# A change to a kernel

A Trainium2 kernel in Tile for eight cores. Each change is traced through the code before it is run; then its result is given, and at the end why.

## The inputs

From the reference program:

~~~python
D_MODEL = 1024
BATCH = 1
SEQ = 256
DEPTH = 2
N_MIXERS = 2
N_SSD_LAYERS = (DEPTH + 1) // 2
N_HGRN_LAYERS = DEPTH // 2
NORM_EPS = 1e-6
SSD_EXPAND = 2
SSD_D_INNER = SSD_EXPAND * D_MODEL
SSD_HEAD_DIM = 64
SSD_N_HEADS = SSD_D_INNER // SSD_HEAD_DIM
SSD_N_GROUPS = 4
SSD_HEADS_PER_GROUP = SSD_N_HEADS // SSD_N_GROUPS
SSD_D_STATE = 128
SSD_CONV_WIDTH = 4
SSD_CONV_DIM = SSD_D_INNER + 2 * SSD_N_GROUPS * SSD_D_STATE
SSD_IN_DIM = SSD_D_INNER + SSD_CONV_DIM + SSD_N_HEADS
SSD_NORM_GROUP = SSD_D_INNER // SSD_N_GROUPS
SSD_CHUNK = 128
HGRN_EXPAND = 128
HGRN_N_HEADS = D_MODEL // HGRN_EXPAND
HGRN_K_DIM = HGRN_EXPAND
HGRN_V_DIM = D_MODEL // HGRN_N_HEADS
HGRN_FORGET_DIM = HGRN_N_HEADS * HGRN_K_DIM
HGRN_IN_DIM = 2 * HGRN_FORGET_DIM + 2 * D_MODEL
HGRN_CHUNK = 64
PEER_N_KEYS = 128
PEER_N_EXPERTS = PEER_N_KEYS * PEER_N_KEYS
PEER_N_HEADS = 8
PEER_D_QUERY = 256
PEER_D_HALF = PEER_D_QUERY // 2
PEER_TOPK = 16
PEER_TOKEN_BLOCK = 128
~~~

The reference program's inputs, by name, type and shape, before any split over the cores:

~~~text
x: bfloat16 [1, 256, 1024]
mix_norm_g: bfloat16 [2, 1024]
ffn_norm_g: bfloat16 [2, 1024]
final_norm_g: bfloat16 [1024]
ssd_w_in: bfloat16 [1, 1024, 5152]
ssd_conv_w: bfloat16 [1, 4, 3072]
ssd_conv_b: bfloat16 [1, 3072]
ssd_dt_bias: bfloat16 [1, 32]
ssd_a_log: bfloat16 [1, 32]
ssd_d_skip: bfloat16 [1, 32]
ssd_norm_g: bfloat16 [1, 2048]
ssd_w_out: bfloat16 [1, 2048, 1024]
hgrn_w_in: bfloat16 [1, 1024, 4096]
hgrn_lb_logits: bfloat16 [2, 1024]
hgrn_norm_g: bfloat16 [1, 128]
hgrn_w_out: bfloat16 [1, 1024, 1024]
peer_w_query: bfloat16 [2, 1024, 2048]
peer_sub_keys: bfloat16 [2, 8, 2, 128, 128]
peer_u: bfloat16 [2, 16384, 1024]
peer_v: bfloat16 [2, 16384, 1024]
~~~

## The kernel

This version passes the check below. Parts that the changes do not touch are left out, as marked.

~~~python
# ... lines 1 to 10 stand in the diff
F32 = mybir.dt.float32
U32 = mybir.dt.uint32
HF = mybir.dt.float16
OP = mybir.AluOpType
AF = mybir.ActivationFunctionType
AX = mybir.AxisListType
# ... lines 17 to 22 stand in the diff
        "peer_v": (None, C8, None),
        "peer_w_query": (None, None, C8),
# ... lines 25 to 32 left out
def _consts():
    p = np.arange(128)
    ident = np.eye(128)
# ... lines 36 to 38 left out
    iota = np.repeat(np.arange(128), NT)[None, :].repeat(128, 0)
    j = np.arange(32)
    masks = []
    for m in (16, 8, 4, 2, 1):
        same = (j[:, None] // (2 * m)) == (j[None, :] // (2 * m))
        masks.append(same & (j[:, None] % (2 * m) < m) & (j[None, :] % (2 * m) >= m))
    masks.append(j[:, None] == j[None, :])
# ... lines 46 to 62 stand in the diff
        cdram = nc.inline_tensor(cnp, name="consts")
        NCST = cnp.shape[1]
        cst = pp.tile([128, NCST], BF, name="cst")
# ... lines 66 to 74 stand in the diff
        ones = cst[:, 256:384]
        bigm = cst[:, 384:512]
        iota = cst[:, 512 : 512 + 128 * NT]
        mo = 512 + 128 * NT
# ... lines 79 to 85 stand in the diff
        ridx = {}
        def addrows(key, src, n):
            nonlocal r0
            S.dma_start(out=rows[r0 : r0 + n, :], in_=src)
# ... lines 90 to 105 left out
        addrows("lb", ins["hgrn_lb_logits"][:, :], 2)
        addrows("hng", ins["hgrn_norm_g"][:, :], 1)
# ... lines 108 to 113 stand in the diff
        hT = pp.tile([128, 8, 256], HF, name="hT")
        xres = pp.tile([128, 256], F32, name="xres")
        cols = pp.tile([128, 128], F32, name="cols")
        Mw = [pp.tile([128, 8, 256], HF, name=f"M{l}") for l in range(2)]
        Uraw = lambda: pp.tile([128, 8, 1024], BF, name="Uraw", tag="Uraw", bufs=2)
        UT = pp.tile([128, 8, 2048], BF, name="UT")
# ... lines 120 to 125 left out
        def rsqrt_from(ps_ap, out_ap, tmp_ap, n):
            S.activation(tmp_ap, ps_ap, AF.Ln, bias=epsc[:], scale=1.0 / n)
            S.activation(out_ap, tmp_ap, AF.Exp, scale=-0.5)
        def ag_x(dst, src):
            tile_mesh_allgather_device(tc, dst, src, "R p f -> S p R f", replica_groups=RG)
# ... lines 131 to 138 left out
            t = pp.tile([128, 16, 1024], BF, name="Vw", tag="Vw", bufs=1)
# ... lines 140 to 168 left out
        def make_ut(l, half, raw):
            for t in range(8):
                p = bank("t", [128, 1024], BF)
                for i in range(8):
                    PE.transpose(p[:, i * 128 : i * 128 + 128], raw[:, i, t * 128 : t * 128 + 128], ident)
                dst = UT[:, t, half * 1024 : half * 1024 + 1024]
                g = col("ffn", l * 8 + t)
                if t % 2 == 0:
# ... lines 177 to 183 stand in the diff
            gs = pid // 2
            SY.dma_start(out=w[:, :, 768:772], in_=wsrc(pid * 4 + 5120, 4))
            SY.dma_start(out=w[:, :, 512:640], in_=wsrc(gs * 128 + 4096, 128))
            SY.dma_start(out=w[:, :, 640:768], in_=wsrc(gs * 128 + 4608, 128))
            SY.dma_start(out=w[:, :, 256:512], in_=wsrc(pid * 256 + 2048, 256))
            SY.dma_start(out=w[:, :, 0:256], in_=wsrc(pid * 256, 256))
# ... lines 190 to 205 left out
            rn = sp.tile([128, 2], F32, name="rn")
# ... lines 207 to 237 left out
            for t in range(2):
                G.tensor_scalar(diagD[:, t, :], ident, dcol[:, t : t + 1], None, OP.mult)
# ... lines 240 to 246 stand in the diff
            u_ = sp.tile([128, 2, 4], F32, name="u_")
            V.tensor_tensor(
                u_[:],
                pdt[:, 0:8].rearrange("p (t h) -> p t h", t=2),
                dcf[:, 0:1, :].to_broadcast([128, 2, 4]),
                OP.add,
            )
            ab = sp.tile([128, 2, 4], F32, name="ab")
# ... lines 255 to 258 left out
            V.scalar_tensor_tensor(dt[:], u_[:], 0.0, ab[:], OP.max, OP.add)
            dA = sp.tile([128, 2, 4], F32, name="dA")
            V.scalar_tensor_tensor(
                dA[:], dt[:], -1.0, av[:].unsqueeze(1).to_broadcast([128, 2, 4]), OP.mult, OP.mult
            )
# ... lines 264 to 270 stand in the diff
                mm(pac[:, 4:8], ones, hl[:, 0, z, :], z == 0, False)
            for z in range(2):
                mm(pac[:, 4:8], tri, hl[:, 1, z, :], False, z == 1)
            nacs = sp.tile([128, 8], F32, name="nacs")
            V.tensor_scalar(nacs[:], pac[:, 0:8], -1.0, None, OP.mult)
            hb = sp.tile([128, 2, 2, 4, 128], BF, name="hb", tag="sB")
            G.tensor_copy(
                hb[:].rearrange("p a b c d -> p (a b c) d"),
                hl[:].rearrange("p a b c -> p (a b c)").unsqueeze(2).to_broadcast([128, 16, 128]),
# ... lines 280 to 286 stand in the diff
                    mm(p[:, 128:256], hb[:, 1, z, h, :], tri, False, False)
                mm(p[:, 0:128], ident, bigm, False, True)
                for z in range(2):
                    mm(p[:, 256:384], hb[:, 0, z, h, :], ones, z == 0, False)
                for z in range(2):
                    mm(p[:, 256:384], hb[:, 1, z, h, :], tri, False, False)
                mm(p[:, 256:384], ident, bigm, False, True)
                S.activation(dec[:, h, 0:256], p[:, 0:256], AF.Exp, bias=nacs[:, h : h + 1])
                S.activation(dec[:, h, 256:384], p[:, 256:384], AF.Exp, bias=nacs[:, 4 + h : 5 + h])
            xraw = sp.tile([128, 4, 260], HF, name="xraw")
            V.memset(xraw[:, :, 0:3], 0.0)
# ... lines 298 to 317 stand in the diff
            V.tensor_copy(cbt[:], p[:, 0:384])
            V.tensor_tensor(dec[:], dec[:], cbt[:].unsqueeze(1).to_broadcast([128, 4, 384]), OP.mult)
            p = bank("t", [128, 1024], HF)
            for t in range(2):
                for u in range(2):
                    PE.transpose(p[:, (t * 2 + u) * 128 : (t * 2 + u) * 128 + 128], xbc[:, u, t * 128 : t * 128 + 128], identh[:])
            xdt = sp.tile([128, 8, 64], HF, name="xdt")
            V.tensor_tensor(
                xdt[:],
                p[:, 0:512].rearrange("p (a e) -> p a e", e=64),
                dt[:].rearrange("p t h -> p (t h)").unsqueeze(2).to_broadcast([128, 8, 64]),
                OP.mult,
# ... lines 330 to 336 stand in the diff
                    po = p[hh * 64 : hh * 64 + 64, :]
                    mm(po[:, 0:256], xdt[:, h, :], dec[:, h, 0:256], False, False, skip_group_check=True)
                    mm(po[:, 128:256], xdt[:, 4 + h, :], dec[:, h, 256:384], False, hh == 1, skip_group_check=True)
                V.tensor_tensor(yg[:, u, :], p[:, 0:256], zs[:, u, :], OP.mult)
            yall = sp.tile([128, 8, 2, 256], HF, name="yall")
            tile_mesh_allgather_device(
# ... lines 343 to 345 left out
                "R p f -> S p R f",
                replica_groups=RG,
            )
# ... lines 349 to 362 stand in the diff
                        mm(po[:, gg, :], wos[:, g * 4 + q, :], yall[:, g * 2 + q // 2, q % 2, :], q == 0, q == 3)
                    for q in range(4):
                        mm(p[:, gg, :], ones, ysq[:, g * 2 + q // 2, q % 2, :], q == 0, q == 3)
                sl2 = slice(g2 * 2, g2 * 2 + 2)
                rsqrt_from(p[:], rg[:, sl2], rg[:, sl2], 512)
                V.tensor_tensor(og[:, sl2], po[:], rg[:, sl2], OP.mult)
            V.tensor_tensor(og[:, 0:2], og[:, 0:2], og[:, 2:4], OP.add)
            V.tensor_tensor(og[:, 0], og[:, 0], og[:, 1], OP.add)
            V.tensor_tensor(xres[:], xres[:], og[:, 0], OP.add)
# ... lines 372 to 473 stand in the diff
                        AF.Exp,
                        bias=nb[:, t : t + 1],
# ... lines 476 to 551 stand in the diff
            SY.dma_start(out=who[:], in_=ins["hgrn_w_out"][0].rearrange("(t p) c -> p t c", p=128))
            for q in range(4):
                SY.dma_start(
# ... lines 555 to 562 stand in the diff
            lb = sp.tile([128, 2], F32, name="lb")
            ld = sp.tile([128, 2], F32, name="ld")
            V.tensor_tensor(ld[:, 0:1], col("lb", 0), col("lb", 1), OP.subtract)
            V.tensor_tensor(ld[:, 1:2], col("lb", 1), col("lb", 0), OP.subtract)
# ... lines 567 to 576 stand in the diff
                mm(pf[:, 256:512], whs[:, d, 0:128], hT[:, d, :], d == 0, d == 7)
            sg = sp.tile([128, 256], F32, name="sg")
            S.activation(sg[:], pf[:, 0:256], AF.Exp, scale=-1.0)
            V.tensor_scalar(sg[:], sg[:], 1.0, None, OP.add)
            V.reciprocal(sg[:], sg[:])
# ... lines 582 to 585 left out
            G.memset(one_f[:], 1.0)
            V.tensor_tensor_scan(b[:], one_f[:], lf[:], 0.0, OP.mult, OP.add)
            kk = sp.tile([128, 256], HF, name="kk")
            nlb = sp.tile([128, 1], F32, name="nlb")
            V.tensor_scalar(nlb[:], lb[:, 1:2], -1.0, None, OP.mult)
# ... lines 591 to 603 stand in the diff
            S.activation(gg[:], pg[:, 0:256], AF.Exp, scale=-1.0)
            V.tensor_scalar(gg[:], gg[:], 1.0, None, OP.add)
            V.reciprocal(gg[:], gg[:])
            gs_ = sp.tile([128, 256], F32, name="gs_")
            V.scalar_tensor_tensor(gs_[:], pg[:, 0:256], col("hng"), gg[:], OP.mult, OP.mult)
# ... lines 609 to 619 left out
            QE = sp.tile([128, 9, 256], HF, name="QE")
            KE = sp.tile([128, 9, 256], HF, name="KE")
            for a, z in ((0, 3), (3, 8)):
                S.activation(E[:, a:z], D[:, a:z], AF.Exp)
                V.tensor_tensor(QE[:, a:z], E[:, a:z], qq[:].unsqueeze(1).to_broadcast([128, z - a, 256]), OP.mult)
# ... lines 625 to 631 stand in the diff
                mm(p128[0:64, 128 + c * 64 : 192 + c * 64], KE[:, 1, o : o + 64], QE[:, 1, o + 64 : o + 128], True, True)
# ... lines 633 to 642 left out
            S.copy(attT[:, 1, :], p128[:, 0:128])
            a02 = attT[:, 0:3:2, :]
            V.tensor_copy(a02[0:64, :, 64:128], p128[0:64, 128:256].rearrange("p (c l) -> p c l", c=2))
            for k in range(2):
                S.copy(
# ... lines 648 to 654 stand in the diff
                    for lv in range(6):
                        lh = KE[:, 3 + lv, o : o + 32] if lv < 5 else kk[:, o : o + 32]
                        rh = QE[:, 3 + lv, o : o + 32] if lv < 5 else qq[:, o : o + 32]
                        mm(pd[kb * 32 : kb * 32 + 32, c, lv, :], lh, rh, True, True)
            md = sp.tile([128, 2, 6, 32], BF, name="md")
            V.tensor_tensor(
# ... lines 661 to 663 left out
                OP.mult,
            )
            m2 = sp.tile([128, 2, 3, 32], BF, name="m2")
            V.tensor_tensor(m2[:], md[:, :, 0:3, :], md[:, :, 3:6, :], OP.add)
            V.tensor_tensor(m2[:, :, 0, :], m2[:, :, 0, :], m2[:, :, 1, :], OP.add)
# ... lines 669 to 675 stand in the diff
            S.activation(osq[:], po[:, 0:256], AF.Square)
            mm(po[:, 256:512], ones, osq[:], True, True)
            orr = sp.tile([128, 256], F32, name="orr")
            rsqrt_from(po[:, 256:512], orr[:], orr[:], 128)
            V.tensor_tensor(orr[:], orr[:], gs_[:], OP.mult)
            yh = sp.tile([128, 256], HF, name="yh")
# ... lines 682 to 688 stand in the diff
            wq1, sk1 = load_q(1, sp)
            make_m(1, wq1, sk1, sp)
            make_ut(1, 0, nxt["u"][0])
            make_ut(1, 1, nxt["u"][1])
# ... lines 693 to 712 stand in the diff
~~~

## The check

Each version is built for the chip and then run in the instruction-level simulator with its race detector on. The run must end, and the outputs must be finite and agree with the reference within bounds. A version can fail by a data race, a semaphore race, a deadlock, NaN or inf, wrong values, a read of memory that it has not written, or a refusal by the build. The simulator fills memory that was never written with NaN and refuses most reads of bytes that still belong to an earlier tile. Tile gives a tile its slot at its first write; tiles of one tag take their slots in the order in which the code first writes them, while other ready work may be reordered; a deadlock over slots is found when the kernel is built.

## Change 1, to the kernel above

~~~diff
--- before.py
+++ after.py
@@ -1,10 +1,10 @@
+from contextlib import contextmanager
 import numpy as np
 import ml_dtypes
 from concourse import bass, mybir
 from concourse.kernels.custom_comms.mesh import (
     tile_mesh_allgather_device,
     tile_mesh_alltoall_device,
-    tile_mesh_reducescatter_device,
 )
 RG = [list(range(8))]
 BF = mybir.dt.bfloat16
@@ -17,6 +17,8 @@
 C8 = ("core_a", "core_b", "hbm")
 EPS = 1e-6
 NT = 8
+BLK = ((0, 2, 16), (2, 2, 5), (4, 12, 3))
+NC_ = sum(na * w for _, na, w in BLK)
 def input_shard_spec():
     return {
         "peer_u": (None, C8, None),
@@ -46,17 +48,23 @@
     mk = np.stack(masks, 1).reshape(32, 192).astype(np.float64)
     mk = np.tile(mk, (4, 1))
     i16 = np.tile(np.arange(16), 16)[None, :].repeat(128, 0)
-    return np.concatenate([c, iota, mk, i16], 1).astype(ml_dtypes.bfloat16)
+    kc = np.arange(128)[None, :].repeat(128, 0)
+    cc = np.concatenate([(a0 + np.arange(na * w) // w) * 16 + np.arange(na * w) % w for a0, na, w in BLK])
+    cc = cc[None, :].repeat(128, 0)
+    return np.concatenate([c, iota, mk, i16, kc, cc], 1).astype(ml_dtypes.bfloat16)
 def kernel(tc, ins, outs):
     nc = tc.nc
     V, S, G, PE, SY = nc.vector, nc.scalar, nc.gpsimd, nc.tensor, nc.sync
     out = outs[0]
-    with (
-        tc.sbuf_pool(name="pers", bufs=1) as pp,
-        tc.psum_pool(name="ps", bufs=1) as psp,
-    ):
-        def bank(tag, shape, dt=F32, bufs=2):
-            return psp.tile(shape, dt, name="ps_" + tag, tag=tag, bufs=bufs)
+    with tc.sbuf_pool(name="pers", bufs=1) as pp:
+        psum = {}
+        @contextmanager
+        def stage(name, **bufs):
+            with tc.sbuf_pool(name=name, bufs=1) as sp_, tc.psum_pool(name="ps_" + name, bufs=1) as q:
+                psum["pool"], psum["bufs"] = q, bufs
+                yield sp_
+        def bank(tag, shape, dt=F32):
+            return psum["pool"].tile(shape, dt, name="ps_" + tag, tag=tag, bufs=psum["bufs"][tag])
         def mm(o, l, r, start, stop, **k):
             PE.matmul(o, lhsT=l, rhs=r, start=start, stop=stop, **k)
         cnp = _consts()
@@ -66,9 +74,6 @@
         pid = SY.partition_id()
         x = ins["x"]
         wi = ins["ssd_w_in"]
-        xn = pp.tile([128, 2, 1024], BF, name="xn")
-        SY.dma_start(out=xn[:], in_=x[0].rearrange("(t p) d -> p t d", p=128))
-        SY.dma_start(out=cst[:], in_=cdram[:])
         ident = cst[:, 0:128]
         tri = cst[:, 128:256]
         triones = cst[:, 128:384]
@@ -79,7 +84,6 @@
         mask6 = cst[:, mo : mo + 192]
         iota16 = cst[:, mo + 192 : mo + 448]
         identh = pp.tile([128, 128], HF, name="identh")
-        V.tensor_copy(identh[:], ident)
         rows = pp.tile([128, 128], BF, name="rows")
         V.memset(rows[:], 0.0)
         r0 = 0
@@ -108,6 +112,11 @@
         dtb = pp.tile([128, 3, 4], BF, name="dtb")
         for q, nm in enumerate(("ssd_dt_bias", "ssd_a_log", "ssd_d_skip")):
             S.dma_start(out=dtb[:, q, :], in_=ins[nm][:, :].to_broadcast([128, 4]))
+        xb = pp.tile([128, 256], HF, name="xb")
+        xall = pp.tile([128, 8, 256], HF, name="xall")
+        xah = [pp.tile([128, 8, 128], HF, name=f"xah{t}") for t in range(2)]
+        kcode = pp.tile([128, 128], U32, name="kcode")
+        ccode = pp.tile([128, NC_], U32, name="ccode")
         epsc = pp.tile([128, 1], F32, name="epsc")
         V.memset(epsc[:], EPS)
         xs_sl = pp.tile([128, 2, 128], BF, name="xs_sl")
@@ -177,7 +186,13 @@
                     V.tensor_scalar(dst, p[:], g, None, OP.mult)
                 else:
                     S.activation(dst, p[:], AF.Copy, scale=g)
-        with tc.sbuf_pool(name="ssd", bufs=1) as sp:
+        with stage("ssd", t=2, m=4, u=2) as sp:
+            xn = sp.tile([128, 2, 1024], BF, name="xn", tag="ysq")
+            SY.dma_start(out=xn[:], in_=x[0].rearrange("(t p) d -> p t d", p=128))
+            SY.dma_start(out=cst[:], in_=cdram[:])
+            V.tensor_copy(identh[:], ident)
+            V.tensor_copy(kcode[:], cst[:, mo + 448 : mo + 576])
+            V.tensor_copy(ccode[:], cst[:, mo + 576 : mo + 576 + NC_])
             w = sp.tile([128, 8, 772], BF, name="wssd")
             def wsrc(off, n):
                 return wi[0, :, bass.ds(off, n)].rearrange("(t p) c -> p t c", p=128)
@@ -240,7 +255,7 @@
             for u in range(4):
                 for k in range(4):
                     G.tensor_scalar(diagW[:, u, k, :], ident, col(("cw", u), k), None, OP.mult)
-            pdt = bank("m", [128, 512], bufs=4)
+            pdt = bank("m", [128, 512])
             for t in range(2):
                 for d in range(8):
                     mm(pdt[:, t * 4 : t * 4 + 4], hT[:, d, t * 128 : t * 128 + 128], w[:, d, 768:772], d == 0, d == 7)
@@ -264,7 +279,7 @@
             hl = sp.tile([128, 2, 2, 4], BF, name="hl")
             V.tensor_copy(hl[:, :, 0, :], dA[:])
             V.tensor_tensor(hl[:, :, 1, :], dA[:], hl[:, :, 0, :], OP.subtract)
-            pac = bank("m", [128, 512], bufs=4)
+            pac = bank("m", [128, 512])
             for z in range(2):
                 mm(pac[:, 0:4], tri, hl[:, 0, z, :], z == 0, z == 1)
             for z in range(2):
@@ -280,7 +295,7 @@
             )
             dec = sp.tile([128, 4, 384], HF, name="dec")
             for h in range(4):
-                p = bank("m", [128, 512], bufs=4)
+                p = bank("m", [128, 512])
                 for z in range(2):
                     mm(p[:, 0:256], hb[:, 0, z, h, :], triones, z == 0, False)
                 for z in range(2):
@@ -298,20 +313,20 @@
             xbc = sp.tile([128, 4, 256], HF, name="xbc")
             woff = (256, 384, 512, 640)
             for u in (2, 3, 0, 1):
-                p = bank("m", [128, 512], bufs=4)
+                p = bank("m", [128, 512])
                 for d in range(8):
                     mm(p[:, 0:256], w[:, d, woff[u] : woff[u] + 128], hT[:, d, :], d == 0, d == 7)
                 V.tensor_copy(xraw[:, u, 3:259], p[:, 0:256])
                 for k in range(4):
                     mm(p[:, 256:512], diagW[:, u, k, :], xraw[:, u, k : k + 256], k == 0, k == 3)
                 S.activation(xbc[:, u, :], p[:, 256:512], AF.Silu, bias=col(("cb", u)))
-            pz = bank("m", [128, 2, 256], bufs=4)
+            pz = bank("m", [128, 2, 256])
             for u in range(2):
                 for d in range(8):
                     mm(pz[:, u, :], w[:, d, u * 128 : u * 128 + 128], hT[:, d, :], d == 0, d == 7)
             zs = sp.tile([128, 2, 256], HF, name="zs")
             S.activation(zs[:], pz[:], AF.Silu)
-            p = bank("m", [128, 512], bufs=4)
+            p = bank("m", [128, 512])
             mm(p[:, 0:256], xbc[:, 2, 0:128], xbc[:, 3, :], True, True)
             mm(p[:, 256:384], xbc[:, 2, 128:256], xbc[:, 3, 128:256], True, True)
             cbt = sp.tile([128, 384], HF, name="cbt")
@@ -330,7 +345,7 @@
             )
             yg = sp.tile([128, 2, 256], HF, name="yg")
             for u in range(2):
-                p = bank("m", [128, 512], bufs=4)
+                p = bank("m", [128, 512])
                 mm(p[:, 0:256], diagD[:, u, :], xbc[:, u, :], True, False, skip_group_check=True)
                 for hh in range(2):
                     h = u * 2 + hh
@@ -349,14 +364,14 @@
             wos = sp.tile([128, 16, 128], HF, name="wos")
             for t in range(16):
                 G.tensor_scalar(wos[:, t, :], wo[:, t, :], col("sng", t), None, OP.mult)
-            ysq = sp.tile([128, 8, 2, 256], BF, name="ysq")
+            ysq = sp.tile([128, 8, 2, 256], BF, name="ysq", tag="ysq")
             rg = sp.tile([128, 4, 256], F32, name="rg", tag="sA")
             og = sp.tile([128, 4, 256], F32, name="og", tag="sB")
             for g2 in range(2):
                 sl = slice(g2 * 4, g2 * 4 + 4)
                 V.tensor_tensor(ysq[:, sl], yall[:, sl], yall[:, sl], OP.mult)
-                p = bank("m", [128, 2, 256], bufs=4)
-                po = bank("m", [128, 2, 256], bufs=4)
+                p = bank("m", [128, 2, 256])
+                po = bank("m", [128, 2, 256])
                 for gg in range(2):
                     g = g2 * 2 + gg
                     for q in range(4):
@@ -372,102 +387,105 @@
             make_m(0, wq0, sk0, sp)
             make_ut(0, 0, u0a)
             make_ut(0, 1, u0b)
-        def norm_h(xp, need_h=True):
-            xb = xp.tile([128, 256], HF, name="xb", tag="xb")
-            V.tensor_copy(xb[:], xres[:])
-            xall = xp.tile([128, 8, 256], HF, name="xall", tag="xall")
-            ag_x(xall[:], xb[:])
-            xsq = xp.tile([128, 8, 256], BF, name="xsq", tag="xsq")
-            V.tensor_tensor(xsq[:, 0:4], xall[:, 0:4], xall[:, 0:4], OP.mult)
-            S.activation(xsq[:, 4:8], xall[:, 4:8], AF.Square)
-            return xall, xsq
-        def bcast_r(xp, xsq):
-            p = bank("m", [128, 512], bufs=4)
-            for d in range(8):
-                mm(p[:, 0:256], ones, xsq[:, d, :], d == 0, d == 7)
+        ENG = mybir.EngineType
+        def bcast_r(xp, parts):
+            p = bank("t", [128, 512])
+            for xs_, n0, nn in parts:
+                for d in range(8):
+                    mm(p[:, n0 : n0 + nn], ones, xs_[:, d, :], d == 0, d == 7)
             tmp = xp.tile([128, 256], F32, name="lnr", tag="lnr")
             r = xp.tile([128, 256], HF, name="rbc", tag="rbc")
             rsqrt_from(p[:, 0:256], r[:], tmp[:], 1024)
             return r
-        def make_h(xall, r):
+        def make_h(src, n0, nn, r):
             for q in range(2):
                 V.tensor_tensor(
-                    hT[:, q * 4 : q * 4 + 4, :],
-                    xall[:, q * 4 : q * 4 + 4, :],
-                    r[:].unsqueeze(1).to_broadcast([128, 4, 256]),
+                    hT[:, q * 4 : q * 4 + 4, n0 : n0 + nn],
+                    src[:, q * 4 : q * 4 + 4, :],
+                    r[:, n0 : n0 + nn].unsqueeze(1).to_broadcast([128, 4, nn]),
                     OP.mult,
                 )
-        def peer(l, Vw, after_u):
-            with tc.sbuf_pool(name=f"peer{l}", bufs=1) as sp:
-                xall, xsq = norm_h(sp)
-                sc = []
-                for t in range(2):
-                    p = bank("m", [128, 512], bufs=4)
+        def gather_x():
+            V.tensor_copy(xb[:, 0:256], xres[:])
+            ag_x(xall[:], xb[:, 0:256])
+        def square(xp, src, nn, tag):
+            xsq = xp.tile([128, 8, nn], BF, name="xsq", tag=tag)
+            V.tensor_tensor(xsq[:, 0:4], src[:, 0:4, :], src[:, 0:4, :], OP.mult)
+            S.activation(xsq[:, 4:8], src[:, 4:8, :], AF.Square)
+            return xsq
+        def peer(l, Vw, mid_hook):
+            with (
+                stage(f"peer{l}", t=2, m=2, u=4) as sp,
+                tc.manual_schedule(engines={ENG.PE, ENG.Activation, ENG.DVE}),
+            ):
+                S.preload_act_table_set("natural_log_exp_and_others")
+                xsq = square(sp, xall, 256, "xsq")
+                sc = [bank("m", [128, 512]) for _ in range(2)]
+                def scores(t):
                     for d in range(8):
-                        mm(p[:, 0:256], xall[:, d, t * 128 : t * 128 + 128], Mw[l][:, d, :], d == 0, d == 7)
-                    sc.append(p)
-                pn = bank("m", [128, 512], bufs=4)
+                        mm(sc[t][:, 0:256], xall[:, d, t * 128 : t * 128 + 128], Mw[l][:, d, :], d == 0, d == 7)
+                scores(0)
+                rb = bcast_r(sp, [(xsq, 0, 256)])
+                scores(1)
+                pn = bank("t", [128, 512])
                 for t in range(2):
                     for d in range(8):
                         mm(pn[:, t : t + 1], xsq[:, d, t * 128 : t * 128 + 128], ones[:, 0:1], d == 0, d == 7)
                 rn = sp.tile([128, 2], F32, name="rn")
                 rt = sp.tile([128, 2], F32, name="rt")
                 rsqrt_from(pn[:, 0:2], rn[:], rt[:], 1024)
-                rb = bcast_r(sp, xsq)
-                make_h(xall, rb)
+                NEG = -3.0e38
+                pk = sp.tile([128, 2, 2, 128], F32, name="pk")
+                tmp = sp.tile([128, 2, 128], F32, name="tmp")
                 v16 = sp.tile([128, 2, 2, 16], F32, name="v16")
-                i16 = sp.tile([128, 2, 2, 16], U32, name="i16")
+                cand = sp.tile([128, 2, NC_], F32, name="cand")
+                ctmp = sp.tile([128, NC_], F32, name="ctmp")
                 best = sp.tile([128, 2, 16], F32, name="best")
-                pos = sp.tile([128, 2, 16], U32, name="pos")
-                NEG = -3.0e38
-                for t in range(2):
-                    for c in range(2):
-                        s_ = sc[t][:, c * 128 : c * 128 + 128]
-                        tmp = sp.tile([128, 128], F32, name="tmp", tag="tmp", bufs=2)
-                        V.max(v16[:, t, c, 0:8], s_)
-                        V.match_replace(tmp[:], v16[:, t, c, 0:8], s_, NEG)
-                        V.max(v16[:, t, c, 8:16], tmp[:])
-                        V.max_index(i16[:, t, c, 0:8], v16[:, t, c, 0:8], s_)
-                        V.max_index(i16[:, t, c, 8:16], v16[:, t, c, 8:16], tmp[:])
-                    cand = sp.tile([128, 16, 16], F32, name="cand", tag="cand", bufs=2)
-                    V.tensor_tensor(
-                        cand[:],
-                        v16[:, t, 0, :].unsqueeze(2).to_broadcast([128, 16, 16]),
-                        v16[:, t, 1, :].unsqueeze(1).to_broadcast([128, 16, 16]),
-                        OP.add,
-                    )
-                    cf = cand[:].rearrange("p a b -> p (a b)")
-                    ctmp = sp.tile([128, 256], F32, name="ctmp", tag="ctmp", bufs=2)
-                    V.max(best[:, t, 0:8], cf)
-                    V.match_replace(ctmp[:], best[:, t, 0:8], cf, NEG)
-                    V.max(best[:, t, 8:16], ctmp[:])
-                    V.max_index(pos[:, t, 0:8], best[:, t, 0:8], cf)
-                    V.max_index(pos[:, t, 8:16], best[:, t, 8:16], ctmp[:])
+                ab = sp.tile([128, 2, 2, 2, 16], U32, name="ab")
+                abf = sp.tile([128, 2, 2, 2, 16], BF, name="abf")
+                eq = sp.tile([128, 2, 16, 16], BF, name="eq")
                 pay = sp.tile([128, 2, 3, 16], BF, name="pay")
-                ab = sp.tile([128, 2, 2, 16], U32, name="ab")
-                V.tensor_scalar(ab[:, 0], pos[:], 4, None, OP.logical_shift_right)
-                V.tensor_scalar(ab[:, 1], pos[:], 15, None, OP.bitwise_and)
-                abf = sp.tile([128, 2, 2, 16], BF, name="abf")
-                V.tensor_copy(abf[:], ab[:])
-                ibf = sp.tile([128, 2, 2, 16], BF, name="ibf")
-                V.tensor_copy(ibf[:], i16[:])
-                i16v = iota16.rearrange("p (k a) -> p k a", a=16)
-                for t in range(2):
-                    for c in range(2):
-                        eq = sp.tile([128, 16, 16], BF, name="eq", tag="eq", bufs=2)
-                        e_ = V if c == 0 else G
-                        V.tensor_tensor(
-                            eq[:], abf[:, c, t, :].unsqueeze(2).to_broadcast([128, 16, 16]), i16v, OP.is_equal
-                        )
-                        e_.tensor_tensor(
-                            eq[:], eq[:], ibf[:, t, c, :].unsqueeze(1).to_broadcast([128, 16, 16]), OP.mult
-                        )
-                        V.tensor_reduce(pay[:, t, c, :], eq[:], AX.X, OP.max)
+                nb = sp.tile([128, 2], F32, name="nb")
                 ev = sp.tile([128, 2, 16], F32, name="ev")
                 zz = sp.tile([128, 2], F32, name="zz")
-                nb = sp.tile([128, 2], F32, name="nb")
-                V.scalar_tensor_tensor(nb[:], best[:, :, 0], -1.0, rn[:], OP.mult, OP.mult)
-                for t in range(2):
+                zi = sp.tile([128, 2], F32, name="zi")
+                i16v = iota16.rearrange("p (k a) -> p k a", a=16)
+                ijg = [sp.tile([128, 3, 16], BF, name=f"ijg{t}") for t in range(2)]
+                def pick(t):
+                    V.scalar_tensor_tensor(
+                        pk[:, t].bitcast(U32),
+                        sc[t][:, 0:256].rearrange("p (c k) -> p c k", c=2).bitcast(U32),
+                        0xFFFFFF80,
+                        kcode[:].unsqueeze(1).to_broadcast([128, 2, 128]),
+                        OP.bitwise_and,
+                        OP.bitwise_or,
+                    )
+                    for c in range(2):
+                        V.max(v16[:, t, c, 0:8], pk[:, t, c])
+                    for c in range(2):
+                        V.match_replace(tmp[:, c], v16[:, t, c, 0:8], pk[:, t, c], NEG)
+                    for c in range(2):
+                        V.max(v16[:, t, c, 8:16], tmp[:, c])
+                def pair(t):
+                    o = 0
+                    for a0, na, w in BLK:
+                        V.tensor_tensor(
+                            cand[:, t, o : o + na * w].rearrange("p (a b) -> p a b", b=w),
+                            v16[:, t, 0, a0 : a0 + na].unsqueeze(2).to_broadcast([128, na, w]),
+                            v16[:, t, 1, 0:w].unsqueeze(1).to_broadcast([128, na, w]),
+                            OP.add,
+                        )
+                        o += na * w
+                    cu = cand[:, t].bitcast(U32)
+                    V.scalar_tensor_tensor(cu, cu, 0xFFFFFF00, ccode[:], OP.bitwise_and, OP.bitwise_or)
+                    V.tensor_scalar(ab[:, t, 1], v16[:, t].bitcast(U32), 127, None, OP.bitwise_and)
+                    V.max(best[:, t, 0:8], cand[:, t])
+                    V.scalar_tensor_tensor(nb[:, t : t + 1], best[:, t, 0:1], -1.0, rn[:, t : t + 1], OP.mult, OP.mult)
+                    V.match_replace(ctmp[:], best[:, t, 0:8], cand[:, t], NEG)
+                    V.max(best[:, t, 8:16], ctmp[:])
+                    bu = best[:, t].bitcast(U32)
+                    V.tensor_scalar(ab[:, t, 0, 0], bu, 4, 15, OP.logical_shift_right, OP.bitwise_and)
+                    V.tensor_scalar(ab[:, t, 0, 1], bu, 15, None, OP.bitwise_and)
                     S.activation(
                         ev[:, t, :],
                         best[:, t, :],
@@ -476,76 +494,146 @@
                         scale=rn[:, t : t + 1],
                         accum_out=zz[:, t : t + 1],
                     )
-                zi = sp.tile([128, 2], F32, name="zi")
-                V.reciprocal(zi[:], zz[:])
-                for t in range(2):
+                    V.tensor_copy(abf[:, t], ab[:, t])
+                    for c in range(2):
+                        V.tensor_tensor(
+                            eq[:, c], abf[:, t, 0, c].unsqueeze(2).to_broadcast([128, 16, 16]), i16v, OP.is_equal
+                        )
+                    for c in range(2):
+                        V.tensor_tensor(
+                            eq[:, c], eq[:, c], abf[:, t, 1, c].unsqueeze(1).to_broadcast([128, 16, 16]), OP.mult
+                        )
+                    V.tensor_reduce(pay[:, t, 0:2, :], eq[:], AX.X, OP.max)
+                    V.reciprocal(zi[:, t : t + 1], zz[:, t : t + 1])
                     V.tensor_scalar(pay[:, t, 2, :], ev[:, t, :], zi[:, t : t + 1], None, OP.mult)
-                p = bank("t", [128, 1024], BF)
-                for q in range(3):
-                    for t in range(2):
-                        o = q * 256 + t * 128
-                        PE.transpose(p[0:16, o : o + 128], pay[:, t, q, :], ident)
-                payT = sp.tile([16, 3, 256], BF, name="payT")
-                V.tensor_copy(payT[:], p[0:16, 0:768].rearrange("p (q n) -> p q n", q=3))
-                ijg = sp.tile([128, 3, 32], BF, name="ijg")
-                tile_mesh_alltoall_device(tc, ijg[:], payT[:], "R p q (S m) -> S (R p) q m", replica_groups=RG)
+                def send_pay(t):
+                    p = bank("t", [128, 1024], BF)
+                    for q in range(3):
+                        PE.transpose(p[0:16, q * 128 : q * 128 + 128], pay[:, t, q, :], ident)
+                    payT = sp.tile([16, 3, 128], BF, name=f"payT{t}")
+                    S.copy(payT[:], p[0:16, 0:384].rearrange("p (q n) -> p q n", q=3))
+                    tile_mesh_alltoall_device(
+                        tc, ijg[t][:], payT[:], "R p q (S m) -> S (R p) q m", replica_groups=RG
+                    )
                 act = sp.tile([128, 16, 256], BF, name="act")
-                for i2 in range(8):
-                    p = bank("u", [128, 2, 256])
+                ups = {}
+                def u_mm(i2):
+                    p = ups[i2] = bank("u", [128, 2, 256])
                     for ii in range(2):
                         i = i2 * 2 + ii
                         for d in range(8):
                             mm(p[:, ii, :], UT[:, d, i * 128 : i * 128 + 128], hT[:, d, :], d == 0, d == 7)
-                    S.activation(act[:, i2 * 2 : i2 * 2 + 2, :], p[:], AF.Gelu)
-                Gs = sp.tile([128, 8, 16, 32], BF, name="Gs")
-                Gv = Gs[:].rearrange("p s i n -> p (s i) n")
+                def u_act(i2):
+                    S.activation(act[:, i2 * 2 : i2 * 2 + 2, :], ups[i2][:], AF.Gelu)
                 iv = iota.rearrange("p (i n) -> p i n", n=NT)
-                for c in range(32 // NT):
+                Gs = [sp.tile([128, 8, 16, 16], BF, name=f"Gs{t}") for t in range(2)]
+                Gr = [sp.tile([128, 8, 16, 16], BF, name=f"Gr{t}") for t in range(2)]
+                XY = {}
+                def onehot(t, c):
                     nsl = slice(c * NT, c * NT + NT)
                     Y = sp.tile([128, 128, NT], BF, name="Y", tag="Y", bufs=2)
                     X = sp.tile([128, 128, NT], BF, name="X", tag="X", bufs=2)
                     def bc(q):
-                        return ijg[:, q, nsl].unsqueeze(1).to_broadcast([128, 128, NT])
+                        return ijg[t][:, q, nsl].unsqueeze(1).to_broadcast([128, 128, NT])
                     V.tensor_tensor(Y[:], iv, bc(1), OP.is_equal)
                     V.tensor_tensor(X[:], iv, bc(0), OP.is_equal)
                     V.tensor_tensor(X[:], X[:], bc(2), OP.mult)
+                    XY[t, c] = X, Y
+                def gmat(t, c):
+                    X, Y = XY[t, c]
+                    Gv = Gs[t][:].rearrange("p s i n -> p (s i) n")
                     for m4 in range(NT // 4):
-                        p = bank("m", [128, 4, 128], bufs=4)
+                        p = bank("m", [128, 4, 128])
                         for m in range(4):
                             n = m4 * 4 + m
                             mm(p[:, m, :], Y[:, :, n], X[:, :, n], True, True)
                         n0 = c * NT + m4 * 4
-                        dst = Gv[:, :, n0 : n0 + 4]
-                        src = p[:].rearrange("p m i -> p i m")
-                        if m4 % 2:
-                            V.tensor_copy(dst, src)
-                        else:
-                            S.copy(dst, src)
-                Gr = sp.tile([128, 8, 16, 32], BF, name="Gr")
-                tile_mesh_alltoall_device(
-                    tc,
-                    Gr[:].rearrange("p r i n -> p r (i n)"),
-                    Gs[:].rearrange("p r i n -> p r (i n)"),
-                    replica_groups=RG,
-                )
-                after_u()
+                        S.copy(Gv[:, :, n0 : n0 + 4], p[:].rearrange("p m i -> p i m"))
+                def send_g(t):
+                    tile_mesh_alltoall_device(
+                        tc,
+                        Gr[t][:].rearrange("p r i n -> p r (i n)"),
+                        Gs[t][:].rearrange("p r i n -> p r (i n)"),
+                        replica_groups=RG,
+                    )
+                def gate(t):
+                    av_ = act[:, :, t * 128 : t * 128 + 128].rearrange("p i (r n) -> p i r n", r=8)
+                    gv_ = Gr[t][:].rearrange("p r i n -> p i r n")
+                    for q in range(4):
+                        sl = slice(q * 4, q * 4 + 4)
+                        V.tensor_tensor(av_[:, sl], av_[:, sl], gv_[:, sl], OP.mult)
+                yp = [sp.tile([128, 8, 128], BF, name=f"yp{t}") for t in range(2)]
+                yr = [sp.tile([128, 8, 128], BF, name=f"yr{t}") for t in range(2)]
+                vps = {}
+                def v_mm(t, i):
+                    if i == 0:
+                        vps[t] = [bank("u", [128, 4, 128]) for _ in range(2)]
+                    for d in range(8):
+                        mm(
+                            vps[t][d // 4][:, d % 4, :],
+                            Vw[:, i, d * 128 : d * 128 + 128],
+                            act[:, i, t * 128 : t * 128 + 128],
+                            i == 0 and d % 4 == 0,
+                            i == 15,
+                            skip_group_check=True,
+                        )
+                def send_y(t):
+                    S.copy(yp[t][:, 0:4], vps[t][0][:])
+                    V.tensor_copy(yp[t][:, 4:8], vps[t][1][:])
+                    tile_mesh_alltoall_device(tc, yr[t][:], yp[t][:], replica_groups=RG)
+                def sum_y(t):
+                    p = bank("t", [128, 512])
+                    for r in range(8):
+                        mm(p[:, 0:128], ident, yr[t][:, r, :], r == 0, r == 7)
+                    ns = slice(t * 128, t * 128 + 128)
+                    V.tensor_tensor(xb[:, ns], xres[:, ns], p[:, 0:128], OP.add)
+                    ag_x(xah[t][:], xb[:, ns])
+                    V.tensor_tensor(xres[:, ns], xres[:, ns], p[:, 0:128], OP.add)
+                pick(0)
+                make_h(xall, 0, 256, rb)
+                pair(0)
+                u_mm(0)
+                send_pay(0)
+                pick(1)
+                pair(1)
+                u_mm(1)
+                u_mm(2)
+                send_pay(1)
+                u_act(0)
+                u_act(1)
+                u_act(2)
+                u_mm(3)
+                onehot(0, 0)
+                u_act(3)
+                u_mm(4)
+                gmat(0, 0)
+                onehot(0, 1)
+                u_act(4)
+                u_mm(5)
+                gmat(0, 1)
+                send_g(0)
+                onehot(1, 0)
+                u_act(5)
+                u_mm(6)
+                gmat(1, 0)
+                onehot(1, 1)
+                u_act(6)
+                u_mm(7)
+                gmat(1, 1)
+                send_g(1)
+                u_act(7)
+                gate(0)
+                mid_hook()
                 for i in range(16):
-                    av_ = act[:, i, :].rearrange("p (r n) -> p r n", r=8)
-                    V.tensor_tensor(av_, av_, Gr[:, :, i, :], OP.mult)
-                yp = sp.tile([128, 8, 256], BF, name="yp")
-                for d2 in range(4):
-                    p = bank("u", [128, 2, 256])
-                    for dd in range(2):
-                        d = d2 * 2 + dd
-                        for i in range(16):
-                            mm(p[:, dd, :], Vw[:, i, d * 128 : d * 128 + 128], act[:, i, :], i == 0, i == 15)
-                    if d2 % 2:
-                        V.tensor_copy(yp[:, d2 * 2 : d2 * 2 + 2, :], p[:])
-                    else:
-                        S.copy(yp[:, d2 * 2 : d2 * 2 + 2, :], p[:])
-                rs = sp.tile([128, 256], BF, name="rs")
-                tile_mesh_reducescatter_device(tc, rs[:], yp[:], "R p S f -> S p f", op=OP.add, replica_groups=RG)
-                V.tensor_tensor(xres[:], xres[:], rs[:], OP.add)
+                    v_mm(0, i)
+                gate(1)
+                send_y(0)
+                for i in range(16):
+                    v_mm(1, i)
+                    if i == 7:
+                        sum_y(0)
+                send_y(1)
+                sum_y(1)
         nxt = {}
         def after0():
             nxt["u"] = [load_u(1, 0), load_u(1, 1)]
@@ -555,8 +643,9 @@
                     out=wh[:, :, q * 128 : q * 128 + 128],
                     in_=ins["hgrn_w_in"][0, :, bass.ds(pid * 128 + q * 1024, 128)].rearrange("(t p) c -> p t c", p=128),
                 )
+        gather_x()
         peer(0, V0, after0)
-        with tc.sbuf_pool(name="hgrn", bufs=1) as sp:
+        with stage("hgrn", t=2, m=6) as sp:
             whs = sp.tile([128, 8, 512], HF, name="whs")
             for d in range(8):
                 G.tensor_scalar(whs[:, d, :], wh[:, d, :], col("mix", 8 + d), None, OP.mult)
@@ -567,10 +656,11 @@
             S.activation(ld[:], ld[:], AF.Exp)
             V.tensor_scalar(ld[:], ld[:], 1.0, None, OP.add)
             V.reciprocal(lb[:], ld[:])
-            xall, xsq = norm_h(sp)
-            rb = bcast_r(sp, xsq)
-            make_h(xall, rb)
-            pf = bank("m", [128, 512], bufs=4)
+            parts = [(square(sp, xah[t], 128, f"xsq{t}"), t * 128, 128) for t in range(2)]
+            rb = bcast_r(sp, parts)
+            for t in range(2):
+                make_h(xah[t], t * 128, 128, rb)
+            pf = bank("m", [128, 512])
             for d in range(8):
                 mm(pf[:, 0:256], whs[:, d, 128:256], hT[:, d, :], d == 0, d == 7)
             for d in range(8):
@@ -591,13 +681,13 @@
             V.tensor_scalar(kk[:], sg[:], nlb[:], lb[:, 1:2], OP.mult, OP.add)
             qq = sp.tile([128, 256], HF, name="qq")
             V.tensor_copy(qq[:], pf[:, 256:512])
-            pi = bank("m", [128, 2, 128], bufs=4)
+            pi = bank("m", [128, 2, 128])
             for t in range(2):
                 for d in range(8):
                     mm(pi[:, t, :], hT[:, d, t * 128 : t * 128 + 128], whs[:, d, 256:384], d == 0, d == 7)
             iv_ = sp.tile([128, 2, 128], HF, name="iv_")
             S.copy(iv_[:], pi[:])
-            pg = bank("m", [128, 512], bufs=4)
+            pg = bank("m", [128, 512])
             for d in range(8):
                 mm(pg[:, 0:256], whs[:, d, 384:512], hT[:, d, :], d == 0, d == 7)
             gg = sp.tile([128, 256], F32, name="gg")
@@ -625,7 +715,7 @@
                 V.tensor_tensor(KE[:, a:z], E[:, a:z], kk[:].unsqueeze(1).to_broadcast([128, z - a, 256]), OP.mult)
             attT = sp.tile([128, 3, 128], HF, name="attT")
             G.memset(attT[:], 0.0)
-            p128 = bank("m", [128, 512], bufs=4)
+            p128 = bank("m", [128, 512])
             mm(p128[:, 0:128], KE[:, 0, 0:128], QE[:, 0, 128:256], True, True)
             for c in range(2):
                 o = c * 128
@@ -648,7 +738,7 @@
                     a02[k * 64 : k * 64 + 32, :, k * 64 + 32 : k * 64 + 64],
                     p128[k * 64 : k * 64 + 32, 256:320].rearrange("p (c l) -> p c l", c=2),
                 )
-            pd = bank("m", [128, 2, 6, 32], bufs=4)
+            pd = bank("m", [128, 2, 6, 32])
             for c in range(2):
                 for kb in range(4):
                     o = c * 128 + kb * 32
@@ -669,7 +759,7 @@
             for kb in range(4):
                 q_ = slice(kb * 32, kb * 32 + 32)
                 V.tensor_tensor(a02[q_, :, q_], m2[q_, :, 0, :], m2[q_, :, 2, :], OP.add)
-            po = bank("m", [128, 512], bufs=4)
+            po = bank("m", [128, 512])
             mm(po[:, 0:256], iv_[:, 0, :], attT[:, 0:2, :], True, False)
             mm(po[:, 128:256], iv_[:, 1, :], attT[:, 2, :], False, True)
             osq = sp.tile([128, 256], BF, name="osq")
@@ -682,7 +772,7 @@
             V.tensor_tensor(yh[:], po[:, 0:256], orr[:], OP.mult)
             yha = sp.tile([128, 8, 256], HF, name="yha")
             ag_x(yha[:], yh[:])
-            p = bank("m", [128, 512], bufs=4)
+            p = bank("m", [128, 512])
             for d in range(8):
                 mm(p[:, 0:256], who[:, d, :], yha[:, d, :], d == 0, d == 7)
             V.tensor_tensor(xres[:], xres[:], p[:, 0:256], OP.add)
@@ -693,20 +783,20 @@
         V1 = load_v(1)
         def after1():
             SY.dma_start(out=fg[:], in_=ins["final_norm_g"][:].unsqueeze(0).to_broadcast([128, 1024]))
+        gather_x()
         peer(1, V1, after1)
-        with tc.sbuf_pool(name="fin", bufs=1) as sp:
-            xall, xsq = norm_h(sp)
-            pn = bank("m", [128, 512], bufs=4)
-            for t in range(2):
-                for d in range(8):
-                    mm(pn[:, t : t + 1], xsq[:, d, t * 128 : t * 128 + 128], ones[:, 0:1], d == 0, d == 7)
+        with stage("fin", t=2, m=2) as sp:
+            pn = bank("m", [128, 512])
             rn = sp.tile([128, 2], F32, name="rn")
             rt = sp.tile([128, 2], F32, name="rt")
-            rsqrt_from(pn[:, 0:2], rn[:], rt[:], 1024)
             on = sp.tile([128, 2, 1024], BF, name="on")
             for t in range(2):
+                xsq = square(sp, xah[t], 128, f"xsq{t}")
+                for d in range(8):
+                    mm(pn[:, t : t + 1], xsq[:, d, :], ones[:, 0:1], d == 0, d == 7)
+                rsqrt_from(pn[:, t : t + 1], rn[:, t : t + 1], rt[:, t : t + 1], 1024)
                 p = bank("t", [128, 1024], HF)
                 for d in range(8):
-                    PE.transpose(p[:, d * 128 : d * 128 + 128], xall[:, d, t * 128 : t * 128 + 128], identh[:])
+                    PE.transpose(p[:, d * 128 : d * 128 + 128], xah[t][:, d, :], identh[:])
                 V.scalar_tensor_tensor(on[:, t, :], p[:], rn[:, t : t + 1], fg[:], OP.mult, OP.mult)
                 SY.dma_start(out=out[0, t * 128 : t * 128 + 128, :], in_=on[:, t, :])
~~~

### Trace

1. Hunks in order.
- Imports: `contextmanager` in, reduce-scatter out.
- `BLK`, `NC_`, and two constant blocks appended to `cst`.
- One PSUM pool per `stage`; `bank` takes its count from `psum["bufs"]`.
- `xn` moves to the ssd pool under tag `ysq`; the `cst` load and the `identh` copy move there too.
- `xb`, `xall`, `xah`, `kcode`, `ccode` become persistent.
- `bufs=4` is dropped in ssd and hgrn.
- `norm_h` is split into `gather_x` and `square`; `bcast_r(parts)` and `make_h` get new parameters.
- `peer` is rewritten: PE, ACT and DVE in hand-set order, keys packed into float bits, work split into token halves `t`, reduce-scatter replaced by all-to-all plus an identity sum.
- hgrn and fin read `xah`.

2. Constants. 32 + 10 + 36 = 78 = `NC_`. The old columns end at `mo + 448`; `kc` fills `mo+448:mo+576` and `cc` the next 78. The largest code is 15*16+2 = 242; integers to 256 are exact in bf16, so the U32 copies are exact. Does the pruned grid lose a winner? A pair (a,b) of zero-based ranks can be in the top 16 only if (a+1)(b+1) <= 16. Row 0 needs 16 columns, row 1 needs 8, row 2 needs 5, row 3 needs 4, row 4 needs 3, later rows fewer. Widths 16,16,5,5,3 cover all of them.

3. Moved setup. `SY.dma_start(out=cst[:], ...)` precedes `V.tensor_copy(identh[:], ident)` and both code copies in the text, and tile tracking orders the reads behind the DMA. Does sharing `tag="ysq"` harm `xn`? `xn` is 4096 bytes, `ysq` 8192, one slot. The first write of `ysq` waits for the release of `xn`, whose readers lie in left-out lines of the early norm. No printed later line reads `xn`.

4. PSUM sums. ssd at most 2+4+2 = 8 banks, peer 2+2+4 = 8, hgrn 2+6 = 8, fin 2+2. Each tile is at most 2 KiB per partition: 512 F32 or 1024 16-bit. hgrn has no `u` entry; its printed calls ask for `m`, and `make_ut` asks for `t`. The tag that `make_m` uses stands in left-out lines, so this stays unproved.

5. SBUF. Persistent growth is 512+4096+4096+512+312+412 bytes, less 4096 for `xn`, about 6 KiB. hgrn and peer lose their own `xall`. The total cannot be formed from printed lines, so it is skipped.

6. `pick`. `scalar_tensor_tensor` takes scores from PSUM and `kcode` from SBUF: one PSUM tensor input, which the Trainium skill's PSUM page permits. The output goes to SBUF as U32. Is 0xFFFFFF80 a usable immediate? As an fp32 number it would need 25 significant bits and would round to 2^32. The skill's page on scalar operands says that in bit-vector mode an immediate is a raw 32-bit pattern, so the mask survives. How the builder encodes it is not printed, and that leaves some doubt.

7. Values. Replacing 7 bits changes a score by about 2^-16 relative, and 8 bits a sum by about 2^-15. Keys in a row carry distinct codes, so `match_replace` meets no equal pair. `ab[:, t, 1]` takes `v16 & 127` as [128,2,16]; `ab[:, t, 0, 0]` is `(bu>>4)&15`, and the second is `bu&15`. The one-hot compare, multiply and max then give key indices per c into `pay[:, t, 0:2, :]`. `nb` reads `best[:, t, 0:1]` after the first `V.max` wrote it, and `rn` was written by `rsqrt_from` earlier.

8. Can the fixed order stall on slots?
- Tag m: `sc[0]`, `sc[1]` hold both banks. The first `gmat` needs `pick(0)`, then `pick(1)`, both before `onehot(0,0)` on DVE and not dependent on `gmat`.
- Tag t: `bcast_r`, `pn`, then `send_pay(0)` takes the first bank, which ACT has read in `rsqrt_from`; `send_pay(1)` takes `pn`'s. `sum_y` follows the `payT` copies.
- Tag u: tiles 0,1,2,3 fill four banks. `u_mm(4)` needs `u_act(0)`, written earlier on ACT. `u_mm(7)` needs `u_act(3)`. `vps[0]` takes the banks of 4 and 5, `vps[1]` those of 6 and 7; `u_act(7)` is ahead of `v_mm(1,0)`. No wait points at a later instruction of its own chain.

9. Cross-engine chain in `pair(0)`: DVE writes `nb` and `best`, ACT does `ev`, DVE does `reciprocal`. ACT's earlier work is `square` and two `rsqrt_from`, fed by PE's `bcast_r` and `pn`; PE meets `u_mm(0)` only afterwards, and that needs `make_h`, ahead of `pair(0)` on DVE. `X` and `Y` have two slots; `onehot(1,0)` waits for `gmat(0,0)`, which PE has ahead of it. The chain moves on.

10. `v_mm` accumulation. At i=0, d=0 has start true and d=1,2,3 false in one bank; d=4 starts the other. The PSUM page says a first matmul clears the whole bank's bits, so d=1..3 find them clear and overwrite. At i=7 all add; at i=15 all stop. PE keeps matmuls in program order, so d=0 comes first. No later start falls in that bank before `send_y` reads it.

11. All-to-all shapes. `payT` [16,3,128] with m=16 gives [128,3,16] = `ijg[t]`. `Gs[t]` has n=16: c=0 and c=1, each writing `n0` = 0,4 and 8,12, so every column is written. `Gr[t]` index r*16+n matches `(r n)` in `gate`. `yp[t]` block d goes to core d; `yr` holds eight partials, summed by identity in fp32.

12. `sum_y`. PE reaches `sum_y(0)` after `v_mm(1,7)`; its input needs `send_y(0)`, whose copies need `v_mm(0,15)` and, on DVE, `gate(1)`, which waits on `send_g(1)`. All are earlier on PE. `xb` is written before `ag_x`, and `xres` gets the same sum. A later `gather_x` overwriting `xb` is a tracked write after read. How the collective guards remote writes is not printed.

13. Consumers. hgrn forms `xsq` per half; the two groups in `bcast_r` run one after the other at columns 0:128 and 128:256, so the second clear strikes finished data only. In fin, the t=1 start clears bits, not the t=0 column, and Tile serialises the same-bank read by ACT with the PE write. `xah` is written in `peer(1)` before fin reads it.

14. Weighing. No certain fault appeared. The riskiest new access is the packed key with mask 0xFFFFFF80, closed by the raw-pattern rule for bit-vector immediates; the riskiest order is the four-bank `u` rotation, closed by `u_act(4)` to `u_act(7)` standing before the `v_mm` that reuse their banks. Remaining doubt lies with the left-out tag of `make_m`, the builder's encoding and the unseen collectives. The forecast is a pass.

Verdict before the run: it passes the check (chance of passing: 75 in 100).

### Result

The version passed the check.

## Why change 1 passed

A near version deadlocked:

~~~text
concourse.bass_interp.DeadlockException: Deadlock detected!
Tile Vw_1936 (needed by I-1937, InstDMACopy from kernel.py::146) is waiting for a slot of tag 'Vw' (without tag= or offset=, a tile's tag is its name) of pool 'pers' (bufs=1); all of that tag's slots are held by Vw_169.
Tile ps_u_938 (needed by I-939, InstMatmult from kernel.py::65) is waiting for a slot of tag 'u' of pool 'ps' (bufs=2); all of that tag's slots are held by ps_u_865, ps_u_921.
If the tiles on a line above must be live at the same time, raise bufs= for their tag or give some of them another tag.
[cut]
~~~

From that version to this one (the hunks that bear on the fault; 20 others are left out):

~~~diff
--- before.py
+++ after.py
@@ -56,10 +57,13 @@
     V, S, G, PE, SY = nc.vector, nc.scalar, nc.gpsimd, nc.tensor, nc.sync
     out = outs[0]
-    with (
-        tc.sbuf_pool(name="pers", bufs=1) as pp,
-        tc.psum_pool(name="ps", bufs=1) as psp,
-    ):
-        def bank(tag, shape, dt=F32, bufs=2):
-            return psp.tile(shape, dt, name="ps_" + tag, tag=tag, bufs=bufs)
+    with tc.sbuf_pool(name="pers", bufs=1) as pp:
+        psum = {}
+        @contextmanager
+        def stage(name, **bufs):
+            with tc.sbuf_pool(name=name, bufs=1) as sp_, tc.psum_pool(name="ps_" + name, bufs=1) as q:
+                psum["pool"], psum["bufs"] = q, bufs
+                yield sp_
+        def bank(tag, shape, dt=F32):
+            return psum["pool"].tile(shape, dt, name="ps_" + tag, tag=tag, bufs=psum["bufs"][tag])
         def mm(o, l, r, start, stop, **k):
             PE.matmul(o, lhsT=l, rhs=r, start=start, stop=stop, **k)
@@ -412,10 +416,10 @@
         def peer(l, Vw, mid_hook):
             with (
-                tc.sbuf_pool(name=f"peer{l}", bufs=1) as sp,
+                stage(f"peer{l}", t=2, m=2, u=4) as sp,
                 tc.manual_schedule(engines={ENG.PE, ENG.Activation, ENG.DVE}),
             ):
                 S.preload_act_table_set("natural_log_exp_and_others")
                 xsq = square(sp, xall, 256, "xsq")
-                sc = [bank("m", [128, 512], bufs=4) for _ in range(2)]
+                sc = [bank("m", [128, 512]) for _ in range(2)]
                 def scores(t):
                     for d in range(8):
~~~

The easiest break was the PSUM rotation of tag `u` at the start of `peer`, where `tc.manual_schedule` keeps PE, ACT and DVE in written order. PE has `u_mm(0)`, `u_mm(1)`, `u_mm(2)`, then the transposes of `send_pay(1)`. ACT has the `payT` copy of `send_pay(1)` before `u_act(0)`, the first reader that frees a `u` bank. So three `u` tiles must be live together.

In the near version `bank` defaulted to `bufs=2`. The message says `ps_u_938` waits while `ps_u_865` and `ps_u_921` hold both slots. These are `u_mm(2)`, `u_mm(0)` and `u_mm(1)`: tiles and instructions share one count (`ps_u_938` is followed by `I-939`), and the 17 numbers from 921 to 938 are one tile and the 16 matmuls of one `u_mm`. The cycle: `u_mm(2)` needs `u_act(0)`, which stands behind a copy that needs transposes queued on PE behind `u_mm(2)`. The `Vw` line is likely a consequence: the next load waits until this stage's reads of `V0` end.

The line that prevents it is `stage(f"peer{l}", t=2, m=2, u=4)`. Its third bank lets PE reach the transposes; the fourth serves `u_mm(3)`. The per-stage pool makes room: 2 + 2 + 4 = 8 banks, all that PSUM has per the skill page. The slot rule comes from the message, the order from the code.

The trace in hindsight. The forecast was right. Step 8 decided it: with "tiles 0,1,2,3 fill four banks", `u_mm(2)` needs no release, and `u_mm(4)` waits only for `u_act(0)`, written earlier. Step 14 rests the `u` rotation on `u_act(4)` to `u_act(7)`, which is true, but the narrow place was three tiles before `u_act(0)`. Steps 3 and 4 leaned on left-out lines (readers of `xn`, the tag of `make_m`), step 6 on an unprinted encoding of the mask, and step 12 on the collective's unseen guards. The pass settles these doubts for the build and simulator only; the chip was not run.

To carry over. In a hand-ordered multi-engine stage, count the tiles of a tag that one engine writes before the first freeing read on another, including copies queued ahead of that read which depend on the first engine. Compare that count with the tag's slots.
